# A change to a kernel

A Trainium2 kernel in raw Bass. Each change is traced through the code before it is run; then its result is given, and at the end why.

## The inputs

From the reference program:

~~~python
D_MODEL = 1024
BATCH = 1
SEQ = 256
DEPTH = 1
D_MIX = D_MODEL
ATTN_HEADS = 8
HEAD_DIM = 64
D_ATTN = ATTN_HEADS * HEAD_DIM
CONV_GROUPS = 8
D_CONV = D_MIX - D_ATTN
CONV_WIDTH = 3
IDX_HEADS = 8
IDX_DIM = 64
MAX_TOPK = 256
Q_BLOCK = 128
PEER_HEADS = 8
PEER_KEYS = 128
PEER_EXPERTS = PEER_KEYS * PEER_KEYS
PEER_HALF = 128
PEER_QDIM = 2 * PEER_HALF
PEER_TOPK = 16
EPS = 1e-6
SPLITS = [D_ATTN, D_ATTN, D_ATTN, D_CONV, D_CONV, D_CONV, IDX_HEADS * IDX_DIM, IDX_DIM, IDX_HEADS]
D_IN = sum(SPLITS)
GRID_W = 64
CTX_LEN = 256
RET_HEADS = 4
RET_DK = 256
RET_DV = 512
RET_CHUNK = 128
FOURIER_GROUPS = 4
FOURIER_DG = 256
D_FF = 2816
ROPE_BASE = 10000.0
N_MOD = 9
RET_QK = RET_HEADS * RET_DK
RET_V = RET_HEADS * RET_DV
FOURIER_W = FOURIER_GROUPS * FOURIER_DG
IN_COLS = 2 * RET_QK + 2 * RET_V + FOURIER_W + 2 * D_MODEL
_drawn_inputs = setup_inputs
def setup_inputs(seed=0):
    out = dict(first_inputs(seed))
    for name, value in second_inputs(seed + 1).items():
        if name != "x":
            out[name + "_2"] = value
    return out
def setup_inputs(seed=0):
    import zlib
    import numpy as np
    out = dict(_drawn_inputs(seed))
    spreads = {}
    factors = {'norm2_w': 3.5,
     'q_norm_w': 8.0,
     'k_norm_w': 8.0,
     'conv_b': 8.0,
     'attn_out_norm_w': 3.962,
     'conv_out_norm_w': 4.451,
     'c_ctx_2': 5.199,
     'b_ada_2': 3.814,
     'norm_ffn1_2': 8.0,
     'norm_mix_2': 8.0,
     'decay_bwd_2': 21.36,
     'ret_gn_w_2': 26.01,
     'norm_ffn2_2': 30.93,
     'norm_final_2': 7.905}
    for name, (base, spread) in spreads.items():
        noise = np.random.default_rng([zlib.crc32(name.encode()), seed]).standard_normal(out[name].shape)
        drawn = base * np.exp(spread * noise) if base else spread * noise
        out[name] = __import__('jax').numpy.asarray(drawn.astype(out[name].dtype))
    for name, factor in factors.items():
        out[name] = (out[name] * factor).astype(out[name].dtype)
    return out
~~~

## The kernel

This version passes the check below. Parts that the changes do not touch are left out, as marked.

~~~python
from contextlib import ExitStack
import numpy as np
import concourse.bass as bass
from concourse import mybir
ALU = mybir.AluOpType
ACT = mybir.ActivationFunctionType
F32 = mybir.dt.float32
F32R = mybir.dt.float32r
U32 = mybir.dt.uint32
AX_X = mybir.AxisListType.X
P = 128
D = 1024
KD = D // P
L = 256
NT = L // P
EPS = 1e-6
BANKS = 8
BANK = 512
HEADS, HD = 8, 64
# ... lines 20 to 23 left out
SLOTS = PH * PSEL
# ... lines 25 to 40 left out
GBUF = 8
ROW = 2 * D
BATCH = 2
PER_TILE = SLOTS // BATCH
BATCHES = NT * PER_TILE
# ... lines 46 to 65 left out
def shape_constants():
# ... lines 67 to 80 left out
    row, col = (tok // 64).astype(np.float32), (tok % 64).astype(np.float32)
# ... lines 82 to 126 left out
def program(nc, dram, out):
# ... lines 128 to 136 left out
    with ExitStack() as ctx:
        def sb(name, width, dt=F32):
            return ctx.enter_context(nc.sbuf_tensor(name, [P, width], dt))
# ... lines 140 to 143 left out
        def sem(name):
            if name not in sems:
                sems[name] = ctx.enter_context(nc.semaphore(name))
            return sems[name]
        psum = ctx.enter_context(nc.psum_tensor("psum", [P, BANKS, BANK], F32))
        ring, ring_r = twin("ring", RING * SLAB)
        x_t = sb("x_t", KD * L)[:].rearrange("p (k t) -> p k t", k=KD)
# ... lines 151 to 154 left out
        ones = sb("ones", P)
        mod1 = sb("mod1", 48)
        mod2 = sb("mod2", 144)
        mod2_v = mod2[:].rearrange("p (m k s) -> p m k s", m=9, s=2)
        cols = sb("cols", 192)
        silu = cols[:, 0:56]
        rstd = sb("rstd", L)
        arena, arena_r = twin("arena", 27648)
# ... lines 163 to 178 left out
        for i, key in enumerate(("n1", "n2", "ctx1", "ctx2", "x1", "x2", "x3")):
            scale_of[key] = cols[:, 56 + 8 * i:64 + 8 * i]
        half_gate = {"ctx1": cols[:, 112:120], "x1": cols[:, 120:128], "x3": cols[:, 128:136]}
        lg = cols[:, 136:144]
        lg_e, lg_z, lg_z2, lg_s = (cols[:, 144 + 8 * i:152 + 8 * i] for i in range(4))
        fade = cols[:, 176:192]
        ctx_t = arena[:, 0:2048].rearrange("p (k t) -> p k t", k=KD)
# ... lines 186 to 191 stand in the diff
        ik_t = arena[:, G0 + 1024:G0 + 1280]
        idx = arena[:, G0 + 1280:G0 + 1792].rearrange("p (t s) -> p t s", t=NT)
        fill = arena[:, G0 + 1792:G0 + 2304].rearrange("p (t s) -> p t s", t=NT)
        bias = arena[:, G0 + 2304:G0 + 2816].rearrange("p (t s) -> p t s", t=NT)
# ... lines 196 to 221 left out
        rows = [arena[:, G0 + i * ROW:G0 + (i + 1) * ROW] for i in range(GBUF)]
# ... lines 223 to 231 left out
        weights = small[:, 1456:1472].rearrange("p (b n) -> p b n", b=8)
        diag = small[:, 2048:2560].rearrange("p (b n) -> p b n", b=GBUF // 2)
        max8 = small[:, 1472:1480]
        stat = small[:, 2568:2584]
        mxs = small[:, 1496:1504]
        iw = small[:, 1504:1520].rearrange("p (t h) -> p t h", t=NT)
        eps = stat[:, 12:13]
# ... lines 239 to 246 left out
        sq2 = small[:, 0:2048].rearrange("p (k t) -> p k t", k=KD)
# ... lines 248 to 271 left out
        h_hi = small_r[:, 0:2048].rearrange("p (k t) -> p k t", k=KD)
# ... lines 273 to 293 left out
        row_landed = [sem(f"row_landed{i}") for i in range(GBUF)]
        groups, index, bank_of, done_at = [], {}, {}, {}
        cycle, at_bank, tenant = list(range(BANKS)), [0], {}
        sum_banks = [(BANKS - 2, BANKS - 1), (BANKS - 4, BANKS - 3)]
# ... lines 298 to 303 left out
        def emptied(name):
            _, who, count = groups[index[name]]
            return drained[who], count
        block = ctx.enter_context(nc.Block())
        @block.tensor
        def _(pe):
            def begin(name, who):
                bank = cycle[at_bank[0] % len(cycle)]
                at_bank[0] += 1
                if bank in tenant:
                    pe.wait_ge(*tenant[bank])
                count = 1 + sum(g[1] == who for g in groups)
                index[name] = len(groups)
                bank_of[name] = bank
                groups.append((name, who, count))
                tenant[bank] = (drained[who], count)
                return psum[:, bank, :]
# ... lines 321 to 344 left out
            def mm(o, a, b, first, last):
                return nc.tensor.matmul(o, a, b, start=first, stop=last)
            def squares(tag, sq, kb, who="dve"):
                pe.wait_ge(sem("sq_" + tag), 1)
# ... lines 349 to 353 left out
            def mod_turn(m):
                pe.wait_ge(*emptied(f"row{m}"))
# ... lines 356 to 446 left out
            def split_feed_forward(tag, m, f, turns={}, rows={}):
                need = norm_need(m)
                for i in range(11):
                    for half, who in ((0, "act"), (1, "dve")):
# ... lines 451 to 455 left out
                        for j in range(2):
                            _, w_hi, w_lo = next_piece()
                            for k in range(KD):
                                if k in need:
                                    pe.wait_ge(*need.pop(k))
                                last = three(o[:, j * L:(j + 1) * L], w_hi[:, k, :], w_lo[:, k, :], h_hi[:, k, :],
# ... lines 462 to 465 left out
                    if i in rows:
                        (gap_mod_row if rows[i] < GAP + 2 else mod_row_of)(rows[i])
                for i in range(8):
                    o = begin(f"{tag}_y{i}", "dve")
                    for part in range(3):
                        (k0, k1, _, _), w_hi, w_lo = next_piece()
                        if i == 0:
                            pe.wait_ge(sem("hid_split"), 11 * f + k1 // 2)
                        for k in range(k0, k1):
# ... lines 475 to 487 stand in the diff
            pe.wait_ge(sem("silu_c"), 2)
            pe.wait_ge(sem("silu_pad"), 1)
            mod_row_of(0)
            pe.wait_ge(sem("early_landed"), 16)
# ... lines 492 to 496 left out
            o = begin("ik", "act")
            for k in range(KD):
                last = mm(o[:, 0:L], w[:, k, 0:P], h_t[:, k, :], k == 0, k == KD - 1)
# ... lines 500 to 506 left out
            pe.wait_ge(*emptied("ik"))
# ... lines 508 to 515 left out
            for a, tag in ((0, "q"), (1, "k")):
                for i in range(2):
                    pe.wait_ge(*emptied(f"{tag}{i}"))
# ... lines 519 to 552 left out
            pe.wait_ge(*emptied("pt1_3"))
# ... lines 554 to 572 left out
            for i in range(4):
# ... lines 574 to 579 left out
                pe.wait_ge(*emptied(f"pq{2 * i + 1}"))
# ... lines 581 to 598 left out
            def ctx_end(name, ins):
                end(ins)
                done_at[name] = at[0]
            def expert_turn(t):
                pe.wait_ge(sem("experts"), t + 1)
# ... lines 604 to 612 left out
            def context():
# ... lines 614 to 631 left out
                for _ in range(2):
                    yield
                pe.wait_ge(*emptied("fc_b10"))
                for i in range(8):
                    w = next_slab("w2_ffn1", i).rearrange("p (k n) -> p k n", k=KF)
                    o = begin(f"fc_y{i}", "dve")
                    for k in range(KF):
                        last = mm(o[:, 0:L], w[:, k, :], hid_c[:, k, :], k == 0, k == KF - 1)
                        if k in (7, 15):
                            yield
                    ctx_end(f"fc_y{i}", last)
                    release()
                    if "yt0_1" not in done_at and at[0] >= PER_TILE + 2:
# ... lines 645 to 650 stand in the diff
                for _ in range(4):
                    yield
                pe.wait_ge(sem("h_ctx2"), KD)
                for i in range(4):
                    if i % 2 == 0:
                        w = next_slab("w_in_2", 2 + i // 2).rearrange("p (k n) -> p k n", k=KD)
                    o = begin(f"kc{i}", "act")
                    for j in range(2):
                        c = i % 2 * 256 + j * P
                        for k in range(KD):
                            last = mm(o[:, j * L:(j + 1) * L], w[:, k, c:c + P], h_t[:, k, :], k == 0, k == KD - 1)
                        if j:
                            ctx_end(f"kc{i}", last)
# ... lines 664 to 666 left out
                for i in range(8):
# ... lines 668 to 671 left out
                    for k in range(KD):
                        last = mm(o[:, 0:BANK], h_t[:, k, t * P:(t + 1) * P], w[:, k, :], k == 0, k == KD - 1)
                        if k == 3:
                            yield
                    ctx_end(f"vc{i}", last)
                    if t == NT - 1:
                        release()
                    yield
            cycle[:] = range(BANKS - 4)
            ctx_chunks, taken_chunks = context(), 0
            for n in range(BATCHES):
                at[0] = n
                while taken_chunks < context_due(n):
                    next(ctx_chunks, None)
                    taken_chunks += 1
                t, b = divmod(n, PER_TILE)
# ... lines 688 to 705 stand in the diff
            late_mod_row(28)
            split_feature("gf", 1, h_hi_of, h_lo, "act", need=norm_need(3))
            mod_turn(28)
            split_feature("gf", 1, h_hi_of, h_lo, "act", start=1)
# ... lines 710 to 712 left out
            for b in range(2):
                for g in range(FG):
                    if b == 0:
                        pe.wait_ge(sem("folded"), g + 1)
                    o = begin(f"z{b}_{g}", "act")
# ... lines 718 to 722 left out
            pe.wait_ge(*emptied("z1_3"))
# ... lines 724 to 747 left out
            for h in range(RH):
                for t in range(NT):
                    o = begin(f"o{h}_{t}", "dve")
                    for name, weights_, values in (("sc", sc_t, rv), ("cs", cs_t, vc)):
                        pe.wait_ge(*emptied(f"{name}{h}"))
# ... lines 753 to 758 left out
                for t in range(NT):
                    pe.wait_ge(*emptied(f"o{h}_{t}"))
# ... lines 761 to 774 left out
        def _(sp):
            sp.dma_start(prm[:], dram["params"]).then_inc(sem("params"), 16)
            sp.dma_start(x_t.rearrange("p k t -> p (k t)"), dram["x"]).then_inc(sem("x_landed"), 16)
            for n, (name, i, words) in enumerate(slabs):
# ... lines 779 to 787 left out
                if n == second_at:
                    sp.wait_ge(row_landed[GBUF - 2], 16 * (NT * SLOTS // GBUF))
# ... lines 790 to 796 left out
                if n == second_at:
                    for j, last in ((0, 2), (1, GBUF // 2)):
                        sp.wait_ge(sem("row_free_pe"), BATCHES + last)
                        sp.wait_ge(sem("row_free_dve"), BATCHES + last + 1)
# ... lines 801 to 813 left out
        def _(pool):
# ... lines 815 to 822 left out
            for t in range(NT):
                pool.wait_ge(sem("ids"), t + 1)
                with pool.Fori(0, SLOTS // ROUND) as r:
                    for half in range(2):
                        at = (t * SLOTS + half * half_round) // 2
                        pool.wait_ge(sem("row_free_pe"), r * half_round + (at + 1))
# ... lines 829 to 831 left out
                        pool.wait_ge(staged, r * 2 + (t * 2 * SLOTS // ROUND + half + 1))
                        for s in range(half_round):
                            slot = half * half_round + s
                            if s % 2 == 0:
                                pool.wait_ge(sem("row_free_pe"), r * half_round + (at + s // 2 + 1))
                            else:
                                pool.wait_ge(sem("row_free_dve"), r * half_round + (at + s // 2 + 2))
                            pool.sem_inc(sem("row_turn"), 1)
                            nc.gpsimd.indirect_dma_start(
                                rows[slot % GBUF], None, dram["experts"],
                                bass.IndirectOffsetOnAxis(ap=idx_stage[:, slot:slot + 1], axis=0),
                            ).then_inc(row_landed[slot % GBUF], 16)
        @block.scalar
        def _(act):
            taken, roots = [0], [0]
            def root(ap):
# ... lines 848 to 855 stand in the diff
                    i = hi_count[0]
                    hi_count[0] += 1
                    if i >= PIECES:
                        act.wait_ge(*piece_read[i - PIECES])
# ... lines 860 to 867 left out
            def take(name):
                _, who, count = groups[index[name]]
                if name in piece_of:
                    ahead(name)
                taken[0] += 1
                assert who == "act" and count == taken[0], (name, who, count, taken[0])
                act.wait_ge(group_done, index[name] + 1)
                return psum[:, bank_of[name], :]
            def drain(ins):
                ins.then_inc(drained["act"], 1)
            def flat(ap):
                return ap.rearrange("p a t -> p (a t)")
            def copy_out(name, dst, func=ACT.Copy, width=BANK, scale=1.0):
                drain(nc.scalar.activation(dst, take(name)[:, 0:width], func, scale=scale))
            def square(tag, dst, src, kb):
                nc.scalar.activation(flat(dst[:, 0:kb, :]), flat(src), ACT.Square).then_inc(sem("sq_" + tag), 1)
            def normed_hi(m, shift, hi, between={}):
                for k in range(KD):
# ... lines 886 to 888 left out
                    nc.scalar.activation(hi[:, k, :], h_t[:, k, :], ACT.Identity,
                                         bias=shift[:, k:k + 1]).then_inc(sem("h_hi"), 1)
            def whole_h(m, shift):
                for k in range(KD):
                    act.wait_ge(sem("h_split"), KD * m + k + 1)
                    nc.scalar.activation(h_t[:, k, :], h_t[:, k, :], ACT.Identity,
                                         bias=shift[:, k:k + 1]).then_inc(sem("h_whole"), 1)
            turned = [0]
            def mod_row_of(m):
                if 2 <= m < GAP:
                    act.wait_ge(group_done, index[f"mod{m - 2}"] + 1)
                copy_out(f"row{m}", mod_row_at(m))
# ... lines 901 to 907 left out
            def mod_steps(m0, m1, whole=True):
                for m in range(m0, m1):
                    mod_row_of(m)
                    if turned[0] < m:
# ... lines 912 to 918 stand in the diff
                    if names:
                        name = names[k * len(names) // KD]
# ... lines 921 to 930 stand in the diff
                    normed_hi(m, shift, hi)
            def decay_exp(n):
                h, a = divmod(n, 2)
                if n >= 2:
                    act.wait_ge(sem("decay_used"), n - 1)
                nc.scalar.activation(decay_tmp[:, a], late_decay[:, a].rearrange("p t i -> p (t i)"), ACT.Exp,
                                     scale=lg[:, 4 * a + h:4 * a + h + 1]).then_inc(sem("decay_exp"), 1)
            def xi_of(h):
# ... lines 939 to 942 left out
                for a in range(2):
                    last = nc.scalar.activation(xi[:, h % 2, a, :], late_xi[:, a, :], ACT.Exp,
                                                scale=lg[:, 4 * a + h:4 * a + h + 1])
                last.then_inc(sem("xi"), 1)
            def split_ff_act(tag, f, turns, rows={}):
                for i in range(12):
                    if i < 11:
# ... lines 950 to 953 left out
                        drain(nc.scalar.activation(flat(hid[:, 2 * i:2 * i + 2, :]), take(f"{tag}_a{i}"), ACT.Silu))
# ... lines 955 to 960 left out
                    if i:
                        act.wait_ge(*emptied(f"{tag}_b{i - 1}"))
                        nc.scalar.activation(flat(hid_hi[:, 2 * i - 2:2 * i, :]), flat(hid[:, 2 * i - 2:2 * i, :]),
                                             ACT.Copy).then_inc(sem("hid_hi"), 1)
            act.wait_ge(sem("eps"), 1)
# ... lines 966 to 971 left out
            nc.scalar.activation(lg_e, lg_z, ACT.Exp, scale=-1.0).then_inc(sem("lg_exp"), 1)
# ... lines 973 to 988 left out
            for a, tag in ((0, "q"), (1, "k")):
                for i in range(2):
                    o = take(f"{tag}{i}")
                    nc.scalar.activation(flat(raw[:, a, 2 * i:2 * i + 2, :]), o, ACT.Copy)
                    drain(nc.scalar.activation(flat(raw_sq[:, a, 2 * i:2 * i + 2, :]), o, ACT.Square))
            for a, tag in ((0, "q"), (1, "k")):
                for i in range(2):
                    drain(nc.scalar.activation(flat(raw_sq[:, a, 2 * i:2 * i + 2, :]), take(f"{tag}ss{i}"), ACT.Sqrt,
                                               bias=eps, scale=1.0 / HD))
# ... lines 998 to 1000 left out
            def exp_probs(t):
                act.wait_ge(sem("shifted"), t + 1)
                nc.scalar.activation(probs[t], probs[t], ACT.Exp, scale=ATT_SCALE).then_inc(sem("exped"), 1)
# ... lines 1004 to 1021 left out
            for j in range(KA):
                o = take(f"pv{j}")
                nc.scalar.activation(y_att[0:64, j, :], o[0:64, 0:L], ACT.Copy)
                drain(nc.scalar.activation(y_att[64:128, j, :], o[64:128, L:2 * L], ACT.Copy))
# ... lines 1026 to 1039 left out
            norm_hi("n2", 1, mod1[:, 24:32], [f"wo{i}" for i in range(4)], sq1, h_hi_2,
                    between={KD - 2: lambda: split_until(first_peer + 1), KD: lambda: mod_steps(10, 11)})
# ... lines 1042 to 1057 left out
            def context_norm(tag, shift):
                yield done_at["ss_" + tag] + 1
                root(rstd[:])
                yield done_at["ss_" + tag] + 3
                act.wait_ge(sem("normed_" + tag), 1)
                for k in range(KD):
                    nc.scalar.activation(h_t[:, k, :], h_t[:, k, :], ACT.Identity, bias=shift[:, k:k + 1],
                                         scale=scale_of[tag][:, k:k + 1]).then_inc(sem("h_" + tag), 1)
            def context():
                yield 0
                act.wait_ge(sem("ctx_landed"), 16)
                square("ctx1", hid_c, ctx_t, KD)
                yield from context_norm("ctx1", mod2_v[:, 0, :, 1])
                for i in range(11):
                    yield done_at[f"fc_a{i}"] + 1
# ... lines 1073 to 1081 stand in the diff
                    copy_out(f"kc{i}", flat(kc_t[:, 2 * i:2 * i + 2, :]))
                for i in range(8):
                    c, t = divmod(i, NT)
                    yield done_at[f"vc{i}"] + 1
                    copy_out(f"vc{i}", vc[:, t, c * BANK:(c + 1) * BANK])
# ... lines 1087 to 1090 left out
            def gate_and_diagonal(n):
                gate = best.rearrange("p t h n -> p (t h n)")
                act.wait_ge(sem("gates"), n // PER_TILE + 1)
                act.wait_ge(sem("gelus"), n + 1)
# ... lines 1095 to 1100 stand in the diff
                                     scale=weights[:, n % 8, 0:1]).then_inc(sem("diag"), 1)
            act.wait_ge(sem("lg"), 1)
            for a in range(2):
                for t in range(NT):
                    at = EARLY_AT["age"][0] + 2 * a + t
                    for h in range(RH):
                        c = (a * NT + t) * RH + h
                        last = nc.scalar.activation(fade[:, c:c + 1], early[:, at:at + 1], ACT.Exp,
                                                    scale=lg[:, 4 * a + h:4 * a + h + 1])
            last.then_inc(sem("fade"), 1)
            ctx_steps = context()
            due = next(ctx_steps)
            for n in range(BATCHES):
                if n == 0:
                    best_exp(0)
                if n == PER_TILE - 2:
                    best_exp(1)
                act.wait_ge(sem("dots"), BATCH * (n + 1))
                nc.scalar.activation(acts[:, n % 8, :], dots[:, n % 8, :], ACT.Gelu_apprx_tanh).then_inc(sem("gelus"), 1)
                gate_and_diagonal(n)
                while due is not None and due <= n:
                    due = next(ctx_steps, None)
# ... lines 1123 to 1129 stand in the diff
            norm_hi("x2", 3, mod2_v[:, 3, :, 0], [f"f1_y{i}" for i in range(8)], row=28)
            copy_out("gf0", flat(sig[:, 0:2, :]), ACT.Sigmoid)
            mod_turned(28)
            copy_out("gf1", flat(sig[:, 2:4, :]), ACT.Sigmoid)
# ... lines 1134 to 1136 left out
            for b in range(2):
                for g in range(FG):
                    o = take(f"z{b}_{g}").rearrange("p (a s c) -> p a s c", a=2, s=2)
                    z = dft_z[:, b, g].rearrange("p s (c a) -> p a s c", a=2)
                    nc.scalar.activation(z[:, :, 0, :], o[:, :, 0, :], ACT.Copy)
                    drain(nc.scalar.activation(z[:, :, 1, :], o[:, :, 1, :], ACT.Copy, scale=-1.0))
# ... lines 1143 to 1151 left out
            act.wait_ge(*emptied("pf3"))
# ... lines 1153 to 1176 left out
        def _(v):
            taken, steps, roots = [0], {}, [0]
            chain = sem("dve_step")
            def step(ins, s=chain):
                ins.then_inc(s, 1)
                steps[s.name] = steps.get(s.name, 0) + 1
                v.wait_ge(s, steps[s.name])
# ... lines 1184 to 1195 left out
            def take(name):
                _, who, count = groups[index[name]]
                if name in piece_of:
                    ahead(name)
                taken[0] += 1
                assert who == "dve" and count == taken[0], (name, who, count, taken[0])
                v.wait_ge(group_done, index[name] + 1)
                return psum[:, bank_of[name], :]
            def drain(ins):
                step(ins, drained["dve"])
            def flat(ap):
                return ap.rearrange("p a t -> p (a t)")
            TT, TS, STT = nc.vector.tensor_tensor, nc.vector.tensor_scalar, nc.vector.scalar_tensor_tensor
            def rooted(dst):
                roots[0] += 1
                step(nc.vector.reciprocal(dst, dst), sem("root_in"))
                v.wait_ge(sem("root_out"), roots[0])
            def root(name, dst, width, n):
                drain(TS(dst, take(name)[:, 0:width], 1.0 / n, EPS, ALU.mult, ALU.add))
                rooted(dst)
            def context_norm(tag, weight, scale):
                yield done_at["ss_" + tag] + 1
                step(STT(scale_of[tag], scale, 1.0, weight, ALU.add, ALU.mult))
                drain(TS(rstd[:], take("ss_" + tag)[:, 0:L], 1.0 / D, EPS, ALU.mult, ALU.add))
                roots[0] += 1
                root_made = roots[0]
                step(nc.vector.reciprocal(rstd[:], rstd[:]), sem("root_in"))
                yield done_at["ss_" + tag] + 2
                v.wait_ge(sem("root_out"), root_made)
# ... lines 1225 to 1231 stand in the diff
            def rest(dst, src, hi, s):
                step(TT(dst, src, hi.bitcast(F32), ALU.subtract), sem(s))
            def split_modulated(tag, m, weight, scale, shift, hi=h_hi, lo=h_lo, late=None, lag=2, pieces_at=()):
                if late:
                    norm_reciprocal(tag)
                    late()
                step(STT(scale_of[tag], scale, 1.0, weight, ALU.add, ALU.mult))
                if not late:
                    norm_reciprocal(tag)
                for k in range(KD + lag):
# ... lines 1242 to 1247 left out
                    if k >= lag:
                        b = k - lag
                        v.wait_ge(sem("h_hi"), KD * m + b + 1)
                        STT(lo[:, b, :], h_t[:, b, :], shift[:, b:b + 1], hi[:, b, :].bitcast(F32), ALU.add,
                            ALU.subtract).then_inc(sem("h_split"), 1)
            def decay(n):
# ... lines 1254 to 1256 left out
                if a == 0:
                    step(TT(flat(decay_t[:, h]), decay_tmp[:, 0], mask, ALU.mult), sem("decay_used"))
                else:
                    step(TT(decay_tmp[:, 1], decay_tmp[:, 1], mask, ALU.mult))
                    step(TT(flat(decay_t[:, h]), flat(decay_t[:, h]), decay_tmp[:, 1], ALU.add), sem("decay_used"))
            def fade_scores(h):
                v.wait_ge(sem("fade"), 1)
                v.wait_ge(sem("xi"), h + 1)
                for t in range(NT):
                    c = [(a * NT + t) * RH + h for a in range(2)]
                    step(TS(ctx_decay[:, h, t, :], xi[:, h % 2, 0, :], fade[:, c[0]:c[0] + 1], None, ALU.mult))
                    step(STT(ctx_decay[:, h, t, :], xi[:, h % 2, 1, :], fade[:, c[1]:c[1] + 1], ctx_decay[:, h, t, :],
                             ALU.mult, ALU.add), sem("ctx_decay") if t == NT - 1 else chain)
            def late_modulation_2(last, a, b):
                m2 = mod2[:].rearrange("p (j s) -> p j s", s=2)
                v.wait_ge(*emptied(f"mod{last}"))
                step(TT(m2[:, a:b], m2[:, a:b], param("b_ada_2")[:, a:b].unsqueeze(2).to_broadcast([P, b - a, 2]), ALU.add))
            def split_ff_dve(tag, f, gate, after):
                for i in range(12):
# ... lines 1276 to 1280 left out
                    if i < 11:
                        o = take(f"{tag}_b{i}")
                        v.wait_ge(*emptied(f"{tag}_a{i}"))
                        hb = flat(hid[:, 2 * i:2 * i + 2, :])
                        drain(TT(hb, hb, o, ALU.mult))
# ... lines 1286 to 1293 left out
                for i in range(8):
# ... lines 1295 to 1297 left out
                    drain(STT(x_t[:, i, :], take(f"{tag}_y{i}")[:, 0:L], gate[:, i:i + 1], x_t[:, i, :],
# ... lines 1299 to 1303 left out
            def residual(names, dst, gate, per, after, sq=sq2):
                n = 0
                for name in names:
# ... lines 1307 to 1316 left out
                    drain(ins)
            nc.vector.memset(silu[:, 24:56], 0.0).then_inc(sem("silu_pad"), 1)
            step(nc.vector.memset(eps, EPS), sem("eps"))
            step(nc.vector.memset(ones[:], 1.0), sem("ones"))
            v.wait_ge(sem("params"), 16)
            step(STT(lg_z, param("decay"), -1.0, param("decay"), ALU.mult, ALU.max), sem("lg_abs"))
# ... lines 1323 to 1336 left out
            step(STT(lg, lg_s, -2.0, lg_e, ALU.mult, ALU.add), sem("lg"))
            def first_modulation():
                v.wait_ge(*emptied("mod3"))
# ... lines 1340 to 1342 left out
            v.wait_ge(*emptied("iw"))
            for t in range(NT):
# ... lines 1345 to 1347 left out
                for h in range(8):
                    v.wait_ge(*emptied(f"is{t}_{h}"))
# ... lines 1350 to 1365 left out
            for a, tag, dst in ((0, "q", q_t), (1, "k", k_t)):
                for i in range(2):
                    rs = flat(raw_sq[:, a, 2 * i:2 * i + 2, :])
                    v.wait_ge(*emptied(f"{tag}ss{i}"))
# ... lines 1370 to 1372 left out
            def logits(t):
                n, per = (t + 1) * P, 4 // (t + 1)
                for i in range(2 * (t + 1)):
                    o = take(f"at{t}_{i}").rearrange("p (h s) -> p h s", h=per)
                    first = 4 * (i // 2) + i % 2
                    drain(TT(probs[t][:, first:first + 2 * per - 1:2, :], o,
                             bias[:, t, 0:n].unsqueeze(1).to_broadcast([P, per, n]), ALU.add))
                step(nc.vector.tensor_reduce(mxs, probs[t], AX_X, ALU.max))
                step(TT(probs[t], probs[t], mxs.unsqueeze(2).to_broadcast([P, HEADS, n]), ALU.subtract), sem("shifted"))
# ... lines 1382 to 1387 left out
            def rooted_norm(tag):
                v.wait_ge(*emptied("ss_" + tag))
# ... lines 1390 to 1394 left out
            for i in range(2):
                o = take(f"cx{i}").rearrange("p (j t) -> p j t", j=2)
                v.wait_ge(*emptied(f"cc{i}"))
                drain(TT(padded[:, 2 * i:2 * i + 2, 2:2 + L], gate_c[:, 2 * i:2 * i + 2, :], o, ALU.mult))
# ... lines 1399 to 1404 left out
            for i in range(2):
                o = take(f"cb{i}")
                yc = flat(y_conv[:, 2 * i:2 * i + 2, :])
                drain(TT(yc, yc, o, ALU.mult))
            step(nc.vector.memset(stat[:, 0:1], 0.0), sem("y_conv"))
# ... lines 1410 to 1418 left out
            v.wait_ge(*emptied("mod5"))
            step(TT(mod1[:, 16:24], mod1[:, 16:24], param("b_ada")[:, 16:24], ALU.add))
            residual([f"wo{i}" for i in range(4)], x_t, mod1[:, 16:24], 2, "n2", sq1)
            def late_modulation():
                v.wait_ge(*emptied("mod9"))
                step(TT(mod1[:, 24:40], mod1[:, 24:40], param("b_ada")[:, 24:40], ALU.add))
            split_modulated("n2", 1, param("norm2_w"), mod1[:, 32:40], mod1[:, 24:32], h_hi_2, h_lo_2, late_modulation)
            def top16(rows_of):
# ... lines 1427 to 1432 left out
                for n, stage in enumerate(stages):
                    for r, row in enumerate(rows_of):
                        if n:
                            v.wait_ge(chain, mark[r])
                        stage(*row).then_inc(chain, 1)
                        steps[chain.name] = mark[r] = steps.get(chain.name, 0) + 1
                v.wait_ge(chain, steps[chain.name])
            def choose_experts(t):
# ... lines 1441 to 1444 left out
                hi = half_i.rearrange("p (a n) -> p a n", a=2)
                hid_ = half_id.rearrange("p (a n) -> p a n", a=2)
                two = [P, 2, PSEL, PSEL]
                for g in range(PH // 2):
                    v.wait_ge(*emptied(f"ks{t}_{g}"))
# ... lines 1450 to 1477 left out
                step(TT(bt, bt, hsum[:, 0:8].unsqueeze(2).to_broadcast([P, PH, PSEL]), ALU.subtract), sem("best"))
                yield
            def gates(t):
# ... lines 1481 to 1483 left out
                step(TT(best[:, t], best[:, t], hsum[:, 0:8].unsqueeze(2).to_broadcast([P, PH, PSEL]), ALU.mult), sem("gates"))
            def expert_residual(t):
                for i in range(2):
# ... lines 1487 to 1493 left out
                    drain(ins)
            def context():
# ... lines 1496 to 1502 left out
                v.wait_ge(*emptied("ht1_1"))
                yield from context_norm("ctx1", param("norm_ffn1_2"), mod2_v[:, 1, :, 1])
                for i in range(11):
                    yield done_at[f"fc_b{i}"] + 1
                    o = take(f"fc_b{i}")
                    v.wait_ge(*emptied(f"fc_a{i}"))
                    hb = flat(hid_c[:, 2 * i:2 * i + 2, :])
                    drain(TT(hb, hb, o, ALU.mult))
                for i in range(8):
                    yield done_at[f"fc_y{i}"] + 1
                    drain(STT(ctx_t[:, i, :], take(f"fc_y{i}")[:, 0:L], half_gate["ctx1"][:, i:i + 1], ctx_t[:, i, :],
                              ALU.mult, ALU.add))
                    if i == done_at["yt0_after"]:
# ... lines 1516 to 1521 stand in the diff
            v.wait_ge(*emptied(f"row{SPARE}"))
            v.sem_inc(sem("row_free_pe"), GBUF // 2)
            v.sem_inc(sem("row_free_dve"), GBUF // 2 + 1)
            v.wait_ge(*emptied(f"mod{GAP - 1}"))
            def dot_batch(n):
                for s in range(BATCH):
                    g = n * BATCH + s
                    v.wait_ge(row_landed[g % GBUF], 16 * (g // GBUF + 1))
                    u = rows[g % GBUF][:, 0:D]
                    step(nc.vector.tensor_tensor_reduce(u, u, h2[:, n // PER_TILE, :], 1.0, 0.0, ALU.mult, ALU.add,
                                                        dots[:, n % 8, s:s + 1]), sem("dots"))
            def sum_batch(n):
                t, b = divmod(n, PER_TILE)
                v.wait_ge(sem("weights"), BATCH * n + 1)
# ... lines 1536 to 1541 stand in the diff
            for n in range(BATCHES):
                t, b = divmod(n, PER_TILE)
                if b == 0:
                    gates(t)
# ... lines 1546 to 1564 stand in the diff
            split_modulated("x1", 2, param("norm_ffn1_2"), mod2_v[:, 1, :, 0], mod2_v[:, 0, :, 0])
            split_until(first_pieces + PIECES - 1)
            v.wait_ge(sem("late"), 64)
            split_ff_dve("f1", 0, half_gate["x1"], "x2")
            split_modulated("x2", 3, param("norm_mix_2"), mod2_v[:, 4, :, 0], mod2_v[:, 3, :, 0])
            for g in range(FG):
                ahead(f"f{g}")
                v.wait_ge(*emptied(f"f{g}"))
                for a, op in enumerate((ALU.add, ALU.subtract)):
                    step(TT(f_half[:, g, a, :], f_t[:, 2 * g, :], f_t[:, 2 * g + 1, :], op))
                for b, op in enumerate((ALU.add, ALU.subtract)):
                    step(TT(f_fold[:, g, :, b, :], f_half[:, g, :, 0:P], f_half[:, g, :, P:L], op),
                         sem("folded") if b else chain)
            ahead("gf3")
            for i in range(4):
# ... lines 1580 to 1587 left out
                drain(ins)
            v.wait_ge(*emptied("gf3"))
            for i in range(4):
                drain(TT(flat(m_t[:, 2 * i:2 * i + 2, :]), flat(sig[:, 2 * i:2 * i + 2, :]), take(f"pf{i}"), ALU.mult))
            v.wait_ge(*emptied("mod28"))
            cos = rope[:, 0, :].unsqueeze(1).to_broadcast([P, 2, L])
            sin = rope[:, 1, :].unsqueeze(1).to_broadcast([P, 2, L])
            for tag, dst, scale in (("rq", rq_t, DK ** -0.5), ("rk", rk_t, 1.0)):
                for h in range(RH):
# ... lines 1597 to 1599 left out
                    drain(STT(rope_tmp, o, scale, sin, ALU.mult, ALU.mult))
# ... lines 1601 to 1603 left out
            v.wait_ge(*emptied("rv7"))
            v.wait_ge(*emptied("rg7"))
# ... lines 1606 to 1611 left out
            def decay_scores(h):
                drain(TT(flat(sc_t[h % 2]), take(f"sc{h}"), flat(decay_t[:, h]), ALU.mult))
                drain(TT(flat(cs_t[h % 2]), take(f"cs{h}"), flat(ctx_decay[:, h]), ALU.mult))
            decay_scores(0)
            for h in range(RH):
                for t in range(NT):
# ... lines 1618 to 1622 left out
                    drain(TS(o_n[t], o, stat[:, 6:7], stat[:, 8:9], ALU.subtract, ALU.mult))
# ... lines 1624 to 1627 left out
                for t in range(NT):
# ... lines 1629 to 1635 left out
                    drain(ins)
                step(nc.vector.memset(stat[:, 9:10], 0.0), sem("turned"))
            split_gated(RH - 1)
            v.wait_ge(*emptied("ga3"))
# ... lines 1640 to 1643 left out
            for i in range(4):
                s = flat(sig[:, 2 * i:2 * i + 2, :])
                m = flat(m_t[:, 2 * i:2 * i + 2, :])
                drain(TT(s, s, take(f"pr{i}"), ALU.mult))
                step(TT(m, m, s, ALU.add), sem("merged"))
# ... lines 1649 to 1717 left out
~~~

## The check

Each version is built for the chip and then run in the instruction-level simulator with its race detector on. The run must end, and the outputs must be finite and agree with the reference within bounds. A version can fail by a data race, a semaphore race, a deadlock, NaN or inf, wrong values, a read of memory that it has not written, or a refusal by the build. The simulator fills memory that was never written with NaN and refuses most reads of bytes that still belong to an earlier tile.

## Change 1, to the kernel above

~~~diff
--- before.py
+++ after.py
@@ -186,6 +186,7 @@
         h2 = arena[:, 2048:4096].rearrange("p (t d) -> p t d", t=NT)
         y_acc = arena[:, 4096:5120]
         y_of = [y_acc, h2[:, 0, :]]
+        sq_first = y_acc.rearrange("p (k t) -> p k t", k=KD)
         F0, G0 = 5120, 11264
         T0 = G0 + 8192
         iq_t = arena[:, G0:G0 + 1024].rearrange("p (j t) -> p j t", j=4)
@@ -475,13 +476,13 @@
                             last = three(o[:, 0:L], w_hi[:, k - k0, :], w_lo[:, k - k0, :], hid_hi[:, k, :],
                                          hid_lo[:, k, :], k == 0, k == KF - 1)
                         piece_end(last, f"{tag}_y{i}" if part == 2 else None)
-            def squares_by_block(tag, sq=sq2, summed=1):
+            def squares_by_block(tag, sq=sq2, summed=1, tokens=slice(0, L)):
                 o = begin("ss_" + tag, "act")
                 for k in (0, *range(summed, KD)):
                     pe.wait_ge(sem("sq_" + tag), k + 1)
                     if summed > 1 and k == 0:
                         pe.wait_ge(sem("sq_sum_" + tag), 1)
-                    last = mm(o[:, 0:L], ones[:], sq[:, k, :], k == 0, k == KD - 1)
+                    last = mm(o[:, tokens], ones[:], sq[:, k, tokens], k == 0, k == KD - 1)
                 end(last)
             pe.wait_ge(sem("ones"), 1)
             squares("n1", sq1, KD, "act")
@@ -645,6 +646,11 @@
                         expert_turn(0)
                         done_at["yt0_after"] = i
                     yield
+                pe.wait_ge(sem("sq_x1_first"), 1)
+                o = begin("ss_x1_first", "act")
+                for k in range(KD):
+                    last = mm(o[:, 0:P], ones[:], sq_first[:, k, :], k == 0, k == KD - 1)
+                ctx_end("ss_x1_first", last)
                 for _ in range(3):
                     yield
                 ctx_squares("ctx2")
@@ -688,18 +694,20 @@
                 if b == 0:
                     for bank in sum_banks[t]:
                         pe.wait_ge(*tenant[bank])
-                pe.wait_ge(sem("diag"), n + 1)
-                for half, bank in enumerate(sum_banks[t]):
-                    last = mm(psum[:, bank, :], diag[:, n % (GBUF // 2), :],
-                              rows[BATCH * n % GBUF][:, D + half * BANK:D + (half + 1) * BANK], b == 0, b == PER_TILE - 1)
-                last.then_inc(sem("row_free_pe"), 1)
+                if n < BATCHES - 1:
+                    pe.wait_ge(sem("diag"), n + 1)
+                    for half, bank in enumerate(sum_banks[t]):
+                        last = mm(psum[:, bank, :], diag[:, n % (GBUF // 2), :],
+                                  rows[BATCH * n % GBUF][:, D + half * BANK:D + (half + 1) * BANK], b == 0,
+                                  b == PER_TILE - 1 or n == BATCHES - 2)
+                    last.then_inc(sem("row_free_pe"), 1)
                 if b == PER_TILE - 1:
                     for bank in sum_banks[t]:
-                        tenant[bank] = (sem("experts"), t + 1)
+                        tenant[bank] = (sem("banks_added"), t + 1)
             assert next(ctx_chunks, "none") == "none" and taken_chunks == CTX_CHUNKS
             cycle[:] = range(BANKS)
             expert_turn(1)
-            squares_by_block("x1")
+            squares_by_block("x1", tokens=slice(P, L))
             gap_mod_row(22)
             split_feed_forward("f1", 2, 0, {0: 22} | {i + 1: m for i, m in FF_ROWS.items()}, FF_ROWS)
             squares_by_block("x2", summed=KD - 1)
@@ -848,8 +856,8 @@
                 roots[0] += 1
                 act.wait_ge(sem("root_in"), roots[0])
                 nc.scalar.activation(ap, ap, ACT.Sqrt).then_inc(sem("root_out"), 1)
-            def norm_root(tag, n=D):
-                drain(nc.scalar.activation(rstd[:], take("ss_" + tag)[:, 0:L], ACT.Sqrt, bias=eps, scale=1.0 / n))
+            def norm_root(tag, n=D, tokens=slice(0, L)):
+                drain(nc.scalar.activation(rstd[:, tokens], take("ss_" + tag)[:, tokens], ACT.Sqrt, bias=eps, scale=1.0 / n))
             hi_count = [0]
             def split_until(q):
                 while hi_count[0] <= q:
@@ -912,7 +920,7 @@
                         mod_turned(m - 1)
                 if whole:
                     mod_turned(m1 - 1)
-            def norm_hi(tag, m, shift, names, sq=sq2, hi=h_hi, row=None, between={}):
+            def norm_hi(tag, m, shift, names, sq=sq2, hi=h_hi, row=None, between={}, tokens=slice(0, L)):
                 for k in range(KD):
                     if k in between:
                         between[k]()
@@ -921,10 +929,10 @@
                         if name in piece_of:
                             ahead(name)
                         act.wait_ge(*emptied(name))
-                    nc.scalar.activation(sq[:, k, :], x_t[:, k, :], ACT.Square).then_inc(sem("sq_" + tag), 1)
+                    nc.scalar.activation(sq[:, k, tokens], x_t[:, k, tokens], ACT.Square).then_inc(sem("sq_" + tag), 1)
                 if KD in between:
                     between[KD]()
-                norm_root(tag)
+                norm_root(tag, tokens=tokens)
                 if row:
                     mod_row_of(row)
                 if m is not None:
@@ -1073,9 +1081,13 @@
                     if i >= 7:
                         act.wait_ge(sem("combined"), PH // 2 + i - 6)
                     drain(nc.scalar.activation(flat(hid_c[:, 2 * i:2 * i + 2, :]), take(f"fc_a{i}"), ACT.Silu))
+                yield done_at["yt0_1"] + 2
+                act.wait_ge(*emptied("yt0_1"))
+                nc.scalar.activation(sq_first, x_t[:, :, 0:P], ACT.Square).then_inc(sem("sq_x1_first"), 1)
                 yield done_at["fc_y7"] + 2
                 act.wait_ge(*emptied("fc_y7"))
                 square("ctx2", hid_c, ctx_t, KD)
+                drain(nc.scalar.activation(sq_first[:, 0, :], take("ss_x1_first")[:, 0:P], ACT.Sqrt, bias=eps, scale=1.0 / D))
                 yield from context_norm("ctx2", mod2_v[:, 3, :, 1])
                 for i in range(4):
                     yield done_at[f"kc{i}"] + 1
@@ -1095,6 +1107,8 @@
                 for s in (1, 0):
                     nc.scalar.activation(weights[:, n % 8, s:s + 1], gate[:, BATCH * n + s:BATCH * n + s + 1], ACT.Identity,
                                          scale=acts[:, n % 8, s:s + 1]).then_inc(sem("weights"), 1)
+                if n == BATCHES - 1:
+                    return
                 act.wait_ge(sem("weights"), BATCH * (n + 1))
                 act.wait_ge(sem("row_free_pe"), n + 1)
                 nc.scalar.activation(diag[:, n % (GBUF // 2), :], ident, ACT.Identity,
@@ -1123,7 +1137,7 @@
             for _ in ctx_steps:
                 pass
             split_until(first_pieces + PIECES - 1)
-            norm_hi("x1", 2, mod2_v[:, 0, :, 0], ["yt1_0", "yt1_1"])
+            norm_hi("x1", 2, mod2_v[:, 0, :, 0], ["yt1_0", "yt1_1"], tokens=slice(P, L))
             mod_row_of(22)
             act.wait_ge(sem("late"), 64)
             split_ff_act("f1", 0, {0: 22} | {i + 1: m for i, m in FF_ROWS.items()}, FF_ROWS)
@@ -1225,7 +1239,8 @@
                 step(TT(h_t, ctx_t, rstd[:].unsqueeze(1).to_broadcast([P, KD, L]), ALU.mult), sem("normed_" + tag))
             def norm_reciprocal(tag):
                 v.wait_ge(*emptied("ss_" + tag))
-                step(nc.vector.reciprocal(rstd[:], rstd[:]))
+                fresh = rstd[:, P:L] if tag == "x1" else rstd[:]
+                step(nc.vector.reciprocal(fresh, fresh))
             def add_square(tag, k, last, sq=sq2):
                 v.wait_ge(sem("sq_" + tag), k + 1)
                 step(TT(sq[:, 0, :], sq[:, 0, :], sq[:, k, :], ALU.add), sem("sq_sum_" + tag) if k == last else chain)
@@ -1516,6 +1531,8 @@
                         yield done_at["yt0_1"] + 1
                         expert_residual(0)
                 yield from context_norm("ctx2", param("norm_mix_2"), mod2_v[:, 4, :, 1])
+                v.wait_ge(*emptied("ss_x1_first"))
+                step(nc.vector.reciprocal(rstd[:, 0:P], sq_first[:, 0, :]))
             for _ in choose_experts(0):
                 pass
             v.wait_ge(*emptied("ks1_3"))
@@ -1536,6 +1553,17 @@
                 STT(y_of[t], rows[(BATCH * n + 1) % GBUF][:, D:2 * D], weights[:, n % 8, 1:2], y_of[t],
                     ALU.mult, ALU.add).then_inc(sem("row_free_dve"), 1)
                 v.wait_ge(sem("row_free_dve"), GBUF // 2 + 2 + n)
+                if n == BATCHES - 1:
+                    v.wait_ge(sem("weights"), BATCH * n + 2)
+                    step(STT(y_of[t], rows[BATCH * n % GBUF][:, D:2 * D], weights[:, n % 8, 0:1], y_of[t], ALU.mult, ALU.add),
+                         sem("row_free_pe"))
+                    v.sem_inc(sem("experts"), 1)
+            def add_banks(n):
+                t = n // PER_TILE
+                v.wait_ge(sem("row_free_pe"), GBUF // 2 + n + 1)
+                for half, bank in enumerate(sum_banks[t]):
+                    y = y_of[t][:, half * BANK:(half + 1) * BANK]
+                    step(TT(y, y, psum[:, bank, :], ALU.add), sem("banks_added") if half else chain)
             chosen, ctx_steps = choose_experts(1), context()
             due, choices = next(ctx_steps), 0
             dot_batch(0)
@@ -1546,19 +1574,19 @@
                     step(nc.vector.memset(y_of[t], 0.0))
                 if n + 1 < BATCHES:
                     dot_batch(n + 1)
+                if n == BATCHES - 1:
+                    for _ in ctx_steps:
+                        pass
+                    add_banks(n - 1)
                 sum_batch(n)
                 while choices < choice_due(n):
                     next(chosen, None)
                     choices += 1
                 while due is not None and due <= n:
                     due = next(ctx_steps, None)
-                if b == PER_TILE - 1:
-                    v.wait_ge(sem("row_free_pe"), GBUF // 2 + n + 1)
-                    for half, bank in enumerate(sum_banks[t]):
-                        y = y_of[t][:, half * BANK:(half + 1) * BANK]
-                        step(TT(y, y, psum[:, bank, :], ALU.add), sem("experts") if half else chain)
-            for _ in ctx_steps:
-                pass
+                if n == PER_TILE - 1:
+                    add_banks(n)
+                    v.sem_inc(sem("experts"), 1)
             expert_residual(1)
             step(nc.vector.memset(stat[:, 0:1], 0.0), sem("experts_added"))
             split_until(first_pieces + 1)
~~~

### Trace

1. Hunks in order.
- Arena: `sq_first` views `y_acc` (arena 4096:5120) as [P, 8, 128].
- PE `squares_by_block`: gains `tokens`.
- PE context: adds group `ss_x1_first`, after a wait on `sq_x1_first`.
- PE batch loop: batch 127 loses its diagonal matmul and `row_free_pe` increment; the stop flag moves to 126; `sum_banks` tenancy moves to `banks_added`; x1 squares cover 128:256.
- ACT `norm_root` and `norm_hi`: gain `tokens`.
- ACT context: adds a square into `sq_first` and a Sqrt into its block 0. `gate_and_diagonal` returns early at n = 127.
- DVE `norm_reciprocal`: halved for x1. Context gains a reciprocal into `rstd[:, 0:P]`.
- DVE `sum_batch(127)`: gains an STT signalling `row_free_pe`, then `v.sem_inc(sem("experts"), 1)`. `add_banks` is split out, and `experts` now comes from `sem_inc`.

2. Who owns `sq_first`? `y_of[0]` is `y_acc` and `y_of[1]` is `h2[:, 0, :]`, so tile 1 never uses `y_acc`. ACT waits `emptied("yt0_1")` before its Square. The PE transposes of tile 0 have then been read by DVE, and the x_t halves are updated. Dots for tile 0 used `h2[:, 0]` only in batches 0 to 63. The alias is clean.

3. Does PE wait for `sq_x1_first` in a cycle? Take yt0_1 finished at batch n0, at the latest with fc_y7. PE stops in the chunk of n0+1. ACT reaches the Square at n0+2 and needs dots of n0+2. Their rows need `row_free_pe` >= n0+3, which is 4 plus n0-1 PE batches, all done. Diag(n0+2) needs the same n0+3. DVE drains yt0_1 at n0+1, needing no later PE batch. No cycle forms, and no yields were added to PE, so the `CTX_CHUNKS` assertion keeps its count.

4. Group order on ACT: `ss_x1_first` is begun after the fc groups and before `ctx_squares("ctx2")` and kc0. ACT takes it after fc_a10 and before kc0. `take` waits group completion, so the Sqrt overwriting `sq_first[:, 0, :]` follows the matmul reads. The Sqrt input is columns 0:128, exactly those written.

5. `rstd[:, 0:P]`: DVE writes it after `context_norm("ctx2")` has completed its multiply through `step`, and after `emptied("ss_x1_first")`. ACT later writes only `rstd[:, 128:256]` in the x1 norm, and `norm_reciprocal("x1")` inverts only that half. Squares, sums and root for x1 all use 128:256, so no unwritten `sq2` bytes are read by this norm. Both halves of `rstd` are fresh for `split_modulated`. This closes.

6. PSUM accumulation for tile 1: start at n = 64 (b == 0), stop at n = 126. Tile 0 runs 0 to 63 with stop at 63. Batch 127's even row is added by the new STT, its odd row by the old one. `weights[:, n % 8, 0:1]` is awaited with `BATCH * n + 2` = 256. ACT increments `weights` for s = 1 then s = 0 in its FIFO, so 256 means both were written. Every contribution appears once.

7. `row_free_pe` arithmetic: DVE adds 4 at the start; PE increments 127 times, giving 131. `add_banks(126)` waits 4 + 126 + 1 = 131, which is reachable and means every PE increment has landed. DVE's new increment makes 132, ordered after PE's. SP waits 130 and 132: the first covers batches through 125, the second includes DVE's read of the last even row. These counts hold, and so do `diag` waits up to 127. Draining context on DVE at n = 127 needs PE chunks and ACT steps that do not depend on batch 127's sum.

8. `banks_added`: `step(TT(...), sem("banks_added") if half else chain)` increments and then waits 1 for tile 0, 2 for tile 1. Both are real completion waits. For tile 0, `add_banks(63)` has completed before `v.sem_inc(sem("experts"), 1)`, so `expert_turn(0)` reads finished `y_acc`.

9. Is tile 1's `experts` increment equally safe? The lines are `step(STT(y_of[t], ...), sem("row_free_pe"))` then `v.sem_inc(sem("experts"), 1)`. The helper does `ins.then_inc(s, 1)`, `steps[s.name] = steps.get(s.name, 0) + 1`, `v.wait_ge(s, steps[s.name])`. For `row_free_pe`, `steps` counts only increments made through `step`. The initial 4 were made by `v.sem_inc`, and PE's 127 are in another block. In the printed lines this is the first `step` on `row_free_pe`, so it waits for >= 1. The semaphore already holds 131, so the wait passes while the STT may still be running. A correct completion value would be 132.

10. Does the engine order save it? The Trainium skill's PSUM page says sequencer-only instructions, semaphore operations among them, await only dispatch of earlier engine instructions; an increment on one is not a completion signal. The STT writes 1024 fp32 elements per partition of `y_of[1]`, while `experts` can reach 2 immediately after dispatch. Formerly `experts` was attached to the last TT itself.

11. What does PE do next? `expert_turn(1)` starts with `pe.wait_ge(sem("experts"), t + 1)`, so 2, and produces yt1_0 and yt1_1 from tile 1's y. Its remaining lines are omitted. PE's tenancy wait on `banks_added` >= 2 was satisfied before this STT. Nothing printed carries the STT's completion to PE: its only signal is `row_free_pe` at 132, and PE has no printed wait on that. Thus the DVE write to `h2[:, 0, :]` and PE's transpose reads have no edge between them.

12. Operand checks: the new STT uses SBUF tensors and a [P,1] scalar; `add_banks` uses one PSUM input; reciprocal is on SBUF. All are legal. Preceding updates of y are complete through the `row_free_dve` wait of 6 + 127 = 133 and through `banks_added`.

13. The deadlock and coverage suspicions close. The remaining fault is the ineffective wait after the final STT: `experts` reaches 2 without its completion, leaving PE's read of y for tile 1 racing DVE's write. The forecast is a data race reported there, with some doubt left by how the simulator orders a standalone DVE increment.

Verdict before the run: it fails with a data race (chance of passing: 22 in 100).

### Result

The version failed with a data race.

~~~text
RaceCondition: Single-core race (core 0)
READ(arena) without proper synchronization with prior op WRITE(arena) which is DVE instruction #1221, but this READ is only synchronized with DVE instructions through #1220.
Prior Instruction I-15296 : DVE TensorScalarPtr wait:S[weights]>=256 out=[dt.float32@arena_set+2048:[[27648, 128], [1, 1024]]] in=[dt.float32@arena_set+24576:[[27648, 128], [1, 1024]], dt.float32@small_set+1470:[[2584, 128], [1, 1]], dt.float32@arena_set+2048:[[27648, 128], [1, 1024]]] op0=AluOpType.mult reverse0=False op1=AluOpType.add reverse1=False apply_transpose=False is_tensor_scalar_addr=False is_scalar_tensor_tensor=True is_tensor_tensor_scan=False negate_second_output=False  update:S[row_free_pe]++1
Current Instruction I-3114 :  PE Matmult wait:S[act_drained]>=131 out=[dt.float32@psum_set+1536:[[4096, 128], [1, 128]]] in=[dt.float32@early_set:[[791, 128], [1, 128]], dt.float32@arena_set+2048:[[27648, 128], [1, 128]]] start_tensor_calc=True stop_tensor_calc=True is_transpose=True tile_size=(128, 128) tile_position=(0, 0) 
~~~

## Trying a fix

Step 9 found this fault. The prior write is I-15296, DVE #1221, whose `row_free_pe` increment `step` awaits only as 1; the reader is I-3114, PE's transpose from arena 2048, synchronized through #1220. The repair must await 132 before `experts`.

~~~diff
--- before.py
+++ after.py
@@ -1556,6 +1556,7 @@
                 if n == BATCHES - 1:
                     v.wait_ge(sem("weights"), BATCH * n + 2)
-                    step(STT(y_of[t], rows[BATCH * n % GBUF][:, D:2 * D], weights[:, n % 8, 0:1], y_of[t], ALU.mult, ALU.add),
-                         sem("row_free_pe"))
+                    STT(y_of[t], rows[BATCH * n % GBUF][:, D:2 * D], weights[:, n % 8, 0:1], y_of[t],
+                        ALU.mult, ALU.add).then_inc(sem("row_free_pe"), 1)
+                    v.wait_ge(sem("row_free_pe"), GBUF // 2 + BATCHES)
                     v.sem_inc(sem("experts"), 1)
             def add_banks(n):
~~~

The 4 initial credits, PE's 127 increments and the STT's own make 132, equal to `GBUF // 2 + BATCHES`, so the count is reachable only after the STT completes. `experts` then carries that completion to PE, and `expert_residual(1)` follows it. SP's waits of 130 and 132 keep their increments. No space is added. The remaining risk is a later fault in the halved x1 norm or in reuse of `y_acc` by left-out lines. Chance of passing: 85 in 100.

The patched version passed the check.

The run confirms the patch within the check; the patched version was not run on a chip. It cures the fault: `experts` is raised after a wait that the last STT alone can complete, at 132. Nothing of the change is given up. "The repair must await 132 before `experts`" is too strict: PE could also have waited for 132 itself. Tile 0's bare increment needs no mending, since `add_banks(63)` has waited first.

## Why change 1 failed

A wait for a count proves completion only when that count cannot be reached without the awaited increment; this follows from `v.wait_ge`, which passes at any value at or above its count. That a sequencer increment follows dispatch and not completion comes from the Trainium skill's PSUM page. Before the change, `experts` rode on the last TT itself, so it came with that write's completion. A chip is likely harmed by the failing version: PE could transpose stale sums. Not run.

The trace in hindsight. The forecast before the first run was right, with the right cause; steps 9 and 10 decided it. Recounted: 4 + 127 = 131, then 132 after the STT; `weights` 256; `row_free_dve` 5 + 128 = 133. The result settles the doubt left in step 13: the simulator does not treat the standalone increment as covering the STT. Step 11 rested in part on left-out lines of `expert_turn`; the message shows that PE's read had no edge from that write. The patched version's pass bears out, within the check, that the other suspicions were rightly closed.

To carry over. When a helper counts its own increments and then waits, check whether increments that it does not count can bring the semaphore to that count first; if they can, its wait does not prove the instruction complete, and a bare increment after it, with no other covering wait or drain between, promises no more than dispatch.
